# A change to a kernel

A Trainium2 kernel in raw Bass. Each change is traced through the code before it is run; then its result is given, and at the end why.

## The inputs

From the reference program:

~~~python
D_MODEL = 1024
BATCH = 1
SEQ = 512
DEPTH = 2
N_MIXERS = 2
N_CONV = (DEPTH + 1) // 2
N_ATTN = DEPTH // 2
CONV_WIDTH = 31
N_HEADS = 8
HEAD_DIM = D_MODEL // (2 * N_HEADS)
V_DIM = 2 * HEAD_DIM
Q_BLOCK = 128
NUM_BUCKETS = 32
MAX_EXACT = NUM_BUCKETS // 2
MAX_DISTANCE = 128
D_FF = int(math.ceil(8 * D_MODEL / 3 / 256) * 256)
PLE_DIM = 256
EPS = 1e-6
CHUNK = 64
A_HEADS = 8
A_HEAD_DIM = 64
A_WIDTH = A_HEADS * A_HEAD_DIM
IDX_HEADS = 8
IDX_DIM = 64
TOPK_MAX = 256
B_WIDTH = 512
B_GROUPS = 8
SHORT_CONV = 3
C_WIDTH = 512
POOL_WINDOWS = (2, 4, 8, 16)
C_GROUPS = len(POOL_WINDOWS)
C_GROUP_DIM = C_WIDTH // C_GROUPS
D_HEADS = 8
D_NOPE = 64
D_ROPE = 32
D_V = 64
Q_LORA = 384
KV_LORA = 256
ROPE_BASE = 10000.0
D_FF_2 = 2816
FFN_CONV = 3
LN_EPS = 1e-5
RMS_EPS = 1e-6
DN_ALPHA = (2 * DEPTH) ** 0.25
DN_BETA = (8 * DEPTH) ** -0.25
NEG = -1e30
EVEN_IN = sum(EVEN_SIZES)
EVEN_OUT = A_WIDTH + B_WIDTH
ODD_SIZES = (C_WIDTH, Q_LORA, KV_LORA, D_ROPE)
N_ODD = DEPTH // 2
def setup_inputs(seed=0):
    out = dict(first_inputs(seed))
    for name, value in second_inputs(seed + 1).items():
        if name != "x":
            out[name + "_2"] = value
    return out
def setup_inputs(seed=0):
    import zlib
    import numpy as np
    out = dict(_drawn_inputs(seed))
    spreads = {}
    factors = {'attn_lambda_k2': 2.992,
     'ple_norm_g': 3.713,
     'ada_b_2': 3.18,
     'ln_mix_g_2': 3.728,
     'ln_mix_b_2': 3.979,
     'ln_ffn_g_2': 3.982,
     'ln_ffn_b_2': 4.013,
     'q_norm_g_2': 8.0,
     'w_uq_2': 4.317,
     'kv_norm_g_2': 8.0}
    for name, (base, spread) in spreads.items():
        noise = np.random.default_rng([zlib.crc32(name.encode()), seed]).standard_normal(out[name].shape)
        drawn = base * np.exp(spread * noise) if base else spread * noise
        out[name] = __import__('jax').numpy.asarray(drawn.astype(out[name].dtype))
    for name, factor in factors.items():
        out[name] = (out[name] * factor).astype(out[name].dtype)
    return out
~~~

## The kernel

This version passes the check below. Parts that the changes do not touch are left out, as marked.

~~~python
import math
from contextlib import ExitStack
import concourse.bass as bass
import numpy as np
from concourse import mybir
F32 = mybir.dt.float32
F32R = mybir.dt.float32r
ALU = mybir.AluOpType
ACT = mybir.ActivationFunctionType
AX = mybir.AxisListType
P = 128
S = 512
D = 1024
DC = D // P
# ... lines 15 to 17 left out
HC = FC // 2
# ... lines 19 to 31 left out
QK_DIM = NOPE + ROPE
# ... lines 33 to 35 left out
BANKS = 4
# ... lines 37 to 45 left out
PARAM_AT, _n = {}, 0
for _name, _w in PARAM_WIDTHS:
    PARAM_AT[_name] = _n
    _n += _w
N_PARAMS = _n
# ... lines 51 to 67 left out
    stages, loads, tiles_after, split_no, width = {}, [], [], [], []
# ... lines 69 to 71 left out
        stages[name] = (len(loads), slots, tiles)
# ... lines 73 to 117 left out
class Step:
    def __init__(self, first, counter=None, unroll=0):
        self.first, self.counter, self.unroll = first, counter, unroll
    def at(self, f):
        if self.counter is None:
            return f(self.first)
        return f(self.first) + self.counter * (f(self.first + self.unroll) - f(self.first))
def run_steps(engine, n, body, unroll=4, peel=0, tail=0):
# ... lines 126 to 138 left out
        self.seen = {}
    def next(self, sem, n=1):
        self.seen[sem.name] = self.seen.get(sem.name, 0) + n
        return self.seen[sem.name]
    def take(self, sem, n):
        return self.next(sem, n) - n
class Chain:
    def __init__(self, engine, sem):
        self.engine, self.sem = engine, sem
        self.base = self.local = 0
        self.per, self.step_base = 0, 0
    def begin(self, per):
        self.base += self.local
        self.local, self.per = 0, per
    def step(self, st):
        assert self.local in (0, self.per), self.local
        self.local = 0
        self.step_base = st.at(lambda j: j * self.per)
    def end(self, n):
        assert self.local == self.per, self.local
        self.base += n * self.per
        self.local = self.step_base = 0
    def __call__(self, instruction, open_=0):
# ... lines 162 to 164 left out
def build(nc, a, out):
    stages, landed_due, tiles_after, split_no, slot_width, hi_free = plan_slots()
    n_slots = len(slot_width)
    with ExitStack() as ctx:
# ... lines 169 to 173 left out
        def sb(name, width, dt=F32):
            return region(width, (name, 0, width, dt))
        def sem(name):
            return ctx.enter_context(nc.semaphore(name))
        pairs = [region(SLOT, (f"weight_raw{s}", 0, SLOT, F32), (f"weight_lo{s}", 0, SLOT, F32R)) for s in range(RING)]
        raw, w_lo = [r for r, _ in pairs], [l for _, l in pairs]
        w_hi = [sb(f"weight_hi{s}", SLOT, F32R) for s in range(HI_RING)]
        h = sb("h", DC * S)
        u_hi, u_lo = sb("u_hi", DC * S, F32R), sb("u_lo", DC * S, F32R)
        act, act_hi, act_lo = region(FC * S, ("act", 0, FC * S, F32), ("act_hi", 0, HC * S, F32R),
                                     ("act_lo", HC * S, HC * S, F32R))
        arena = sb("arena", 8192)
        tmp = sb("tmp", 8 * S)
        par = sb("par", N_PARAMS)
        con = sb("con", N_CONSTS)
        p_sb, p_lo, p_hi = region(4 * S, ("p_sb", 0, 4 * S, F32), ("p_lo", 0, 2 * S, F32R), ("p_hi", 2 * S, 2 * S, F32R))
# ... lines 190 to 195 stand in the diff
            return t[:, c * S:(c + n) * S]
        def pcol(name, i=0):
            at = PARAM_AT[name] + i
            return par[:, at:at + 1]
        def pcol_at(name, st, f):
            if st.counter is None:
                return pcol(name, f(st.first))
            return par[:, bass.ds(st.at(lambda j: PARAM_AT[name] + f(j)), 1)]
        def chunk_at(t, st, f):
            if st.counter is None:
# ... lines 206 to 210 left out
        ident, flip, ones, ones64 = const("ident"), const("flip"), const("ones"), const("ones64")
        key_fold, chunkmask, ahead = const("key_fold"), const("chunkmask"), const("ahead")
        eps_rms, eps_ln = con[:, CONST_AT["eps"]:CONST_AT["eps"] + 1], con[:, CONST_AT["eps"] + 1:CONST_AT["eps"] + 2]
        sq = [chunk(tmp, 0), chunk(tmp, 1)]
        sum1, sum2 = chunk(tmp, 2), chunk(tmp, 3)
        rinv = [chunk(tmp, 4), chunk(tmp, 5)]
        act_tmp = [chunk(tmp, 6), chunk(tmp, 7)]
# ... lines 218 to 220 left out
        conv_out = arena[:, 0:DC * S]
# ... lines 222 to 258 left out
        def tap_diag(c, t):
            at = pe_base[c] + t
            src, at = (diag_early, at) if c < 5 else (diag_late, at - early_taps)
# ... lines 262 to 294 left out
        tile_used = sem("tile_used")
        h_ready = sem("h_ready")
        squared = sem("squared")
# ... lines 298 to 303 stand in the diff
        lat_ready = sem("lat_ready")
        key_turned = sem("key_turned")
# ... lines 306 to 308 left out
        rinv_done = sem("rinv_done")
        t_ready = sem("t_ready")
        hi_done = sem("hi_done")
        x_ready = sem("x_ready")
# ... lines 313 to 315 left out
        h_out = sem("h_out")
# ... lines 317 to 323 left out
        xn_ready = sem("xn_ready")
# ... lines 325 to 369 left out
        def _(sp):
# ... lines 371 to 377 left out
            def load(name, sources, unroll=4, only=None):
                k0, slots, _ = stages[name]
                def body(st):
                    s = (k0 + st.first) % RING
                    if k0 + st.first >= RING:
                        sp.wait_ge(tile_done, st.at(lambda j: tiles_after[k0 + j - RING]))
                    for dst, src in sources(st, raw[s]):
                        sp.dma_start(dst, src).then_inc(landed[s], 16)
# ... lines 386 to 399 left out
                def f(st, slot):
                    return [
                        (k_by(slot[:, 0:DC * P], DC, P), columns(wa, st, lambda j: at_a + j * P, P)),
                        (k_by(slot[:, DC * P:], kb, P), columns(wb, st, lambda j: at_b + j * P, P)),
                    ]
# ... lines 405 to 468 left out
            sp.wait_ge(tile_done, stages["e_out"][2] + 1)
# ... lines 470 to 482 left out
        def _(pe):
# ... lines 484 to 515 left out
                def body(st):
                    w = slot_of(name, st)
                    for i in range(2):
                        bank = open_tile(t0, st, 2, i)
                        for k in range(kc[i]):
                            mm = product(bank, cols(w, i, k), x[i](k), k == 0, k == kc[i] - 1)
                        mm.then_inc(tile_done, 1)
                    if behind:
                        behind(st.first)
# ... lines 525 to 552 left out
            def stage_down(name):
                t0 = stages[name][2]
                x0 = n.take(x_ready, HC)
                def body(st):
                    w = slot_of(name, st)
                    bank = open_tile(t0, st, 1, 0)
                    for k in range(HC):
                        if k in (0, HC - 1):
                            pe.wait_ge(x_ready, x0 + (HC - 1 if k == 0 else HC))
                        mm = product(bank, halves(w, lambda t: t[:, k * P:(k + 1) * P]),
                                     (chunk(act_hi, k), chunk(act_lo, k)), k == 0, k == HC - 1)
                    mm.then_inc(tile_done, 1)
                run_steps(pe, DC, body, 4)
            def rms_stat(adds=9):
# ... lines 567 to 577 stand in the diff
                for q in range(4):
                    mm = pe.matmul(ps[q * TURN:(q + 1) * TURN, 6, 0:48], const("fold"), rows[:, :, q], start=True, stop=True)
# ... lines 580 to 582 left out
                def body(st):
                    w = slot_of(name, st)
                    for i in range(2):
                        bank = open_tile(t0, st, 2, i)
                        for b in range(2):
                            for k in range(DC):
                                mm = product(bank[:, b * 256:(b + 1) * 256],
                                             halves(xu(k), lambda t: t[:, tok(2 * i + b)]),
                                             halves(w, lambda t: t[:, k * 256:(k + 1) * 256]), k == 0, k == DC - 1)
                        mm.then_inc(tile_done, 1)
                run_steps(pe, stages[name][1], body, 4)
            def attention(kind, behind_first=None):
# ... lines 595 to 598 left out
                    pe.wait_ge(tile_used, stages["e_out"][2] + BANKS)
                def score_tiles(g):
                    nonlocal item
                    for comp in range(C):
                        for b in range(NB):
# ... lines 604 to 612 left out
                            else:
                                seen = nk - 64
# ... lines 615 to 656 left out
            def qkv_attention():
                G = HEADS
                first = stages["qk0"][2]
                x0 = n.take(x_ready, DC)
                l0, s0, q0 = n.take(ln_done, G), n.take(scaled, 4 * G), n.take(squared, G)
# ... lines 662 to 780 left out
            pe.matmul(ps[:, 5, 0:2], ones[0:64, :], lam[0:64, 0:2], start=True, stop=True).then_inc(lam_mm, 1)
            rms_stat()
            def pe_taps(c):
# ... lines 784 to 788 left out
                for t in range(PE_TAPS[c]):
                    mm = pe.matmul(ps[:, 4 + c % 2], tap_diag(c, t), conv_in[c % 3][:, t:t + S], start=t == 0, stop=t == PE_TAPS[c] - 1)
# ... lines 791 to 797 stand in the diff
                    stage_gemm(f"up{i}{part}", wait=part == "a", stat=rms_stat if part == "a" else None)
                    stage_down(f"down{i}{part}")
# ... lines 800 to 837 left out
            pe.wait_ge(relu_done, n.seen["relu_done"])
            pe.wait_ge(tables_landed, 16)
            pe.wait_ge(rows_landed, 32 * HEADS)
# ... lines 841 to 851 stand in the diff
                    pe.matmul(ps[:, 4 if i < 3 else 5], ones, sq[i % 2], start=i in (0, 3), stop=i in (2, 4)).then_inc(stat_done, 1)
            def behind_input(j):
# ... lines 854 to 883 left out
            def pool_products():
# ... lines 885 to 889 left out
                    pe.matmul(bank, w[:, g * P:(g + 1) * P], pool_in[g][:, 16:], start=True, stop=True).then_inc(tile_done, 1)
                pe.wait_ge(tile_used, stages["o_out"][2] + BANKS)
# ... lines 892 to 902 stand in the diff
            link = Chain(dve, d_chain)
            ada_link = Chain(dve, ada_chain)
            items = [0]
            def read_tile(st, f):
                dve.wait_ge(tile_done, st.at(lambda j: f(j) + 1))
                return ps[:, f(st.first) % BANKS]
            def one_tile(t):
                return read_tile(Step(0), lambda _: t)
            def sums_begin(ln):
# ... lines 912 to 918 stand in the diff
                    dve.wait_ge(summed, st.at(lambda j: s0 + 2 + 2 * j))
                    dve.tensor_tensor(sum1, sum1, src, ALU.add).then_inc(summed, 1)
                dve.wait_ge(squared, st.at(lambda j: q0 + j + 1))
                if not ln:
                    dve.wait_ge(summed, st.at(lambda j: s0 + 1 + j))
                dve.tensor_tensor(sum2, sum2, sq[st.first % 2], ALU.add).then_inc(summed, 1)
            def low(t, hi, lo, count):
                dve.wait_ge(hi_done, count)
                dve.tensor_tensor(lo, t, hi.bitcast(F32), ALU.subtract).then_inc(x_ready, 1)
            def low_u(c, count, t=None):
                low(sq[c % 2] if t is None else t, chunk(u_hi, c), chunk(u_lo, c), count)
            def rms_apply(gain, gain_at):
                i0, x0 = n.take(hi_done, DC), n.take(x_ready, DC)
                n.take(t_ready, DC)
                dve.wait_ge(rinv_done, n.next(rinv_done))
                for c in range(DC + 1):
                    if c < DC:
                        if c >= 2 or x0:
                            dve.wait_ge(x_ready, x0 + max(c - 1, 0))
                        dve.scalar_tensor_tensor(sq[c % 2], chunk(h, c), pcol(gain, gain_at + c), rinv[0],
# ... lines 939 to 974 stand in the diff
                        g = mod[:, gate + st.first:gate + st.first + 1] if st.counter is None else \
                            mod[:, bass.ds(st.at(lambda j: gate + j), 1)]
                        if first:
                            t = act_tmp[st.first % 2]
                            link(dve.tensor_scalar(t, bank, g, None, ALU.mult))
                            dve.scalar_tensor_tensor(hc, hc, DN_ALPHA, t, ALU.mult, ALU.add).then_inc(tile_used, 1)
                        else:
                            dve.scalar_tensor_tensor(hc, bank, g, hc, ALU.mult, ALU.add).then_inc(tile_used, 1)
                        if sums:
                            dve.wait_ge(tile_used, st.at(lambda j: BANKS + t0 + j + 1))
                    elif bias is not None:
                        dve.scalar_tensor_tensor(hc, bank, pcol_at(bias, st, lambda j: j), hc,
                                                 ALU.add, ALU.add).then_inc(tile_used, 1)
                    elif scaled:
                        t = act_tmp[st.first % 2]
                        link(dve.tensor_tensor(t, bank, rinv[0], ALU.mult))
# ... lines 991 to 998 stand in the diff
                    i0, _ = n.take(hi_done, DC), n.take(x_ready, DC)
                    for c in range(DC):
                        dve.wait_ge(hi_done, i0 + c + 1)
                        dve.scalar_tensor_tensor(chunk(u_lo, c), chunk(h, c), pcol(gain[0], gain[1] + c), chunk(u_hi, c).bitcast(F32),
                                                 ALU.mult, ALU.subtract).then_inc(x_ready, 1)
                    sums_add(Step(DC - 1), base, chunk(h, DC - 1), ln)
                elif between:
# ... lines 1006 to 1014 stand in the diff
                acc = ada_acc
                for kk in range(2):
# ... lines 1017 to 1020 left out
                    else:
                        ada_link(dve.scalar_tensor_tensor(acc, ada_slot[kk], by, acc, ALU.mult, ALU.add))
                    dve.sem_inc(ada_used, 1)
                if s == 3:
# ... lines 1025 to 1031 left out
                    dve.tensor_reduce(rows, ada_turned.rearrange("p (b n) -> p b n", n=TURN), AX.X, ALU.add).then_inc(ada_fold, 1)
            def up_stage(i, part):
                t0 = stages[f"up{i}{part}"][2]
                a0, y0, i0, x0 = [n.take(s_, HC) for s_ in (act_done, t_ready, hi_done, x_ready)]
# ... lines 1036 to 1039 left out
                def body(st):
                    ada_link.step(st)
                    bank = read_tile(st, lambda j: t0 + 2 * j)
                    dve.tensor_tensor(act_tmp[st.first % 2], bank, rinv[0], ALU.mult).then_inc(gate_scaled, 1)
                    ada_step(i, st, jj)
                    bank = read_tile(st, lambda j: t0 + 2 * j + 1)
                    dve.wait_ge(act_done, st.at(lambda j: a0 + j + 1))
                    t = sq[st.first % 2]
                    dve.wait_ge(x_ready, st.at(lambda j: x0 + j))
                    dve.tensor_tensor(t, act_tmp[st.first % 2], bank, ALU.mult).then_inc(t_ready, 1)
                    dve.wait_ge(t_ready, st.at(lambda j: y0 + j + 1))
                    dve.sem_inc(tile_used, 2)
                    low(t, chunk_at(act_hi, st, lambda j: j), chunk_at(act_lo, st, lambda j: j), st.at(lambda j: i0 + j + 1))
# ... lines 1053 to 1058 left out
            def up_conv_stage(i, layer, part):
                t0 = stages[f"up{i}{part}"][2]
                a0, i0, x0 = n.take(act_done, 3 * HC), n.take(hi_done, HC), n.take(x_ready, HC)
# ... lines 1062 to 1083 left out
            def ple_stage(i, sums):
# ... lines 1085 to 1087 left out
                if sums:
                    base = sums_begin(False)
                link.begin(1)
                def body(st):
                    link.step(st)
                    bank = read_tile(st, lambda j: t0 + 2 * j)
                    dve.tensor_tensor(act_tmp[st.first % 2], bank, rinv[0], ALU.mult).then_inc(gate_scaled, 1)
                    if sums and st.first:
                        sums_add(Step(st.first - 1), base, chunk(h, st.first - 1), False)
                    bank = read_tile(st, lambda j: t0 + 2 * j + 1)
                    dve.wait_ge(act_done, st.at(lambda j: a0 + j + 1))
                    t = act_tmp[st.first % 2]
                    link(dve.tensor_tensor(t, t, bank, ALU.mult))
                    hc = chunk_at(h, st, lambda j: j)
                    dve.tensor_tensor(hc, hc, t, ALU.add).then_inc(tile_used, 2)
# ... lines 1103 to 1118 left out
            def qkv_attention():
# ... lines 1120 to 1122 left out
                i0 = n.take(hi_done, G)
# ... lines 1124 to 1128 left out
                r0, s0 = n.take(rinv_done, G), n.take(scaled, 4 * G)
# ... lines 1130 to 1205 left out
            def attention(kind, beside=None):
# ... lines 1207 to 1209 left out
                o0, s0 = n.take(o_done, G), n.take(scaled, 4 * G)
                n.take(squared, G if norm else 0)
                i0, x0 = [n.take(s_, G if norm else G // 2) for s_ in (hi_done, x_ready)]
# ... lines 1213 to 1292 left out
            base = sums_begin(False)
# ... lines 1294 to 1305 left out
            base = sums_begin(True)
# ... lines 1307 to 1317 left out
            def conv_taps(c):
# ... lines 1319 to 1337 left out
                if c == 0:
                    dve.wait_ge(pe_taps_done, 1)
                    link(dve.tensor_tensor(y, ps[:, 4], y, ALU.add))
                    dve.wait_ge(side_added, side_adds[1])
                    link(dve.tensor_tensor(y, y, side_acc[0], ALU.add))
                    dve.sem_inc(side_used, 1)
                dve.sem_inc(pe_taps_used, 1)
                dve.sem_inc(h_ready, 1)
            conv_gate(0)
            for c in range(DC):
                if c + 1 < DC:
# ... lines 1349 to 1358 stand in the diff
                    dve.wait_ge(bias_stored, 16)
                for part in "ab":
                    up_stage(i, part)
                    if part == "a":
                        dve.wait_ge(p_rounded, i + 1)
                        dve.tensor_tensor(p_lo[:], p_sb[:, 0:2 * S], p_hi[:].bitcast(F32), ALU.subtract).then_inc(p_ready, 1)
                    def late_steps(c):
                        if c in (1, 4):
                            ada_link.begin(0)
# ... lines 1368 to 1378 left out
            i0, _ = n.take(hi_done, DC), n.take(x_ready, DC)
# ... lines 1380 to 1428 left out
            for j in range(4):
# ... lines 1430 to 1432 left out
                dve.sem_inc(tile_used, 2)
                y = chunk(act, E_CV + j)
                link(dve.tensor_scalar(y, e_pad[:, 0:S], pcol("ev_conv_w", j * 3), None, ALU.mult))
                for t in (1, 2):
                    link(dve.scalar_tensor_tensor(y, e_pad[:, t:t + S], pcol("ev_conv_w", j * 3 + t), y, ALU.mult, ALU.add))
                topk_rounds(2)
            t0 = stages["e_gate"][2]
            for t in range(4):
                y = chunk(act, E_CV + t)
                link(dve.tensor_tensor(y, one_tile(t0 + t), y, ALU.mult))
                dve.sem_inc(tile_used, 1)
                dve.sem_inc(t_ready, 1)
            i0, _ = n.take(hi_done, 4), n.take(x_ready, 4)
# ... lines 1446 to 1458 stand in the diff
            for i in range(5):
                link(dve.tensor_copy(lat[i], one_tile(t0 + i)))
                dve.sem_inc(tile_used, 1)
            dve.wait_ge(tables_landed, 32)
            link(dve.tensor_tensor(key_parts, one_tile(t0 + 5), rope_tab[:, S:2 * S], ALU.mult))
            dve.sem_inc(tile_used, 1)
            dve.sem_inc(key_turned, 1)
            sums_of = [tmp[:, 2 * S:2 * S + POOLW], tmp[:, 6 * S:6 * S + POOLW]]
            first = small[:, 0:16]
            def pool_input(g):
                link(dve.memset(pool_in[g][:, 0:16], 0.0))
                link(dve.tensor_copy(pool_in[g][:, 16:], one_tile(stages["o_in"][2] + 6 + g)))
                dve.sem_inc(tile_used, 1)
            def pool_means(g):
                win = WINDOWS[g]
                src, k = pool_in[g], 1
                while k < win:
# ... lines 1476 to 1478 left out
                    src, k = dst, 2 * k
# ... lines 1480 to 1509 left out
            for hd in range(HEADS):
                link(dve.tensor_copy(act[0:NOPE, (8 + hd) * S:(9 + hd) * S], one_tile(t0 + hd)[0:NOPE]))
                dve.sem_inc(tile_used, 1)
# ... lines 1513 to 1515 left out
            for b in range(NB):
                link(dve.tensor_copy(chunk(v_sb, b), one_tile(t0 + HEADS + b)))
                dve.sem_inc(tile_used, 1)
            dve.sem_inc(odd_ready, 1)
            i0, _ = n.take(hi_done, 4), n.take(x_ready, 4)
            n.take(t_ready, 4)
            def pooled(g):
                if g == 0:
                    t0 = stages["o_pool"][2]
                    for i in range(4):
                        dve.tensor_scalar(pool_in[i][:, 16:], one_tile(t0 + i), pcol("pool_scale", i), None, ALU.mult).then_inc(t_ready, 1)
                    dve.wait_ge(t_ready, n.seen["t_ready"])
                    dve.sem_inc(tile_used, 4)
                if g in (2, 3):
                    for i in (2 * g - 4, 2 * g - 3):
# ... lines 1531 to 1541 stand in the diff
            def low_halves(name, first, last):
                k0 = stages[name][0]
                def body(st):
                    j = first + st.first
                    at = lambda x: k0 + first + x
                    r, width = (k0 + j) % RING, slot_width[k0 + j]
                    pool.wait_ge(w_rounded, st.at(lambda x: split_no[at(x)]))
                    pool.tensor_tensor(w_lo[r][:, 0:width], raw[r][:, 0:width], w_hi[(k0 + j) % HI_RING][:, 0:width].bitcast(F32),
                                       ALU.subtract).then_inc(w_ready, 1)
                run_steps(pool, last - first, body, 4, tail=1 if name == "o_in" else 0)
# ... lines 1552 to 1580 left out
            for name, (_, slots, _) in stages.items():
# ... lines 1582 to 1599 left out
                elif name in ("e_out", "o_out"):
                    low_halves(name, 0, 2)
                    normalise({"e_out": "dsa", "o_out": "mla"}[name])
# ... lines 1603 to 1606 left out
        def _(sc):
            n = Tally()
            link = Chain(sc, a_chain)
            def tile_ready(st, f):
# ... lines 1611 to 1621 stand in the diff
                else:
                    for c in range(DC):
                        body(Step(c))
            def split(k):
                st, f = (Step(0), lambda _: k) if isinstance(k, int) else k
# ... lines 1627 to 1633 left out
                sc.activation(w_hi[slot % HI_RING][:, 0:width], raw[slot % RING][:, 0:width], ACT.Copy).then_inc(w_rounded, 1)
# ... lines 1635 to 1637 left out
            def high(dst, src):
                sc.activation(dst, src, ACT.Copy).then_inc(hi_done, 1)
            def ln_table_ahead():
                sc.preload_act_table_set("natural_log")
            def residual(name, ln, per=2, gain=None):
# ... lines 1643 to 1650 left out
                else:
                    s0 = n.take(summed, 9)
# ... lines 1653 to 1665 left out
                if gain is not None:
                    link.begin(0)
                    sc.wait_ge(stat_done, n.next(stat_done))
# ... lines 1669 to 1672 left out
            def inverse_root(src, scale, eps, to, done=rinv_done, mark=None):
                link(sc.activation(to, src, ACT.Ln, bias=eps, scale=scale))
                if mark is not None:
                    sc.sem_inc(mark, 1)
                sc.activation(to, to, ACT.Exp, scale=-0.5).then_inc(done, 1)
            def rms():
                link.begin(0)
                sc.wait_ge(stat_done, n.next(stat_done))
                inverse_root(ps[:, 4], 1.0 / D, eps_rms, rinv[0])
                n.take(x_ready, DC)
# ... lines 1683 to 1697 stand in the diff
                n.next(x_ready)
                sc.activation(sq[c % 2], src, func, bias=bias, scale=scale)
# ... lines 1700 to 1714 stand in the diff
                    bank = tile_ready(st, lambda j: t0 + 2 * j + which)
                    sc.wait_ge(tile_used, st.at(lambda j: BANKS + t0 + 2 * j - 2))
                    bias = pcol_at("conv_b_pw1", st, lambda j: DC + j) if biased else con[:, CONST_AT["zero"]:CONST_AT["zero"] + 1]
                    sc.activation(act_tmp[st.first % 2], bank, func, bias=bias).then_inc(act_done, 1)
                return body
            def scaled_gates(func, count):
                a0 = n.take(gate_scaled, count)
                def body(st):
                    sc.wait_ge(gate_scaled, st.at(lambda j: a0 + j + 1))
                    t = act_tmp[st.first % 2]
                    sc.activation(t, t, func).then_inc(act_done, 1)
# ... lines 1726 to 1742 left out
                def body(st):
                    gate(st)
                    split_after(name, st)
                    sc.wait_ge(t_ready, st.at(lambda j: y0 + j + 1))
                    high(chunk_at(act_hi, st, lambda j: j), sq[st.first % 2])
                    if part == "a" or st.first < HC - 1:
                        ada_load(i, st, jj)
# ... lines 1750 to 1758 left out
                def body(st):
                    for k, (y, at) in enumerate([(act_tmp[st.first % 2], z), (rinv[st.first % 2], FC + z)]):
                        bank = tile_ready(st, lambda j: t0 + 2 * j + k)
                        tap = pcol_at("ffn_conv_w", st, lambda j: layer * 132 + (at + j) * 3 + 2)
                        sc.activation(y, bank, ACT.Copy, scale=tap).then_inc(act_done, 1)
                    split_after(name, st)
                    sc.wait_ge(h_ready, st.at(lambda j: h0 + j + 1))
                    y = rinv[st.first % 2]
                    sc.activation(y, y, ACT.Silu).then_inc(act_done, 1)
                    sc.wait_ge(t_ready, st.at(lambda j: y0 + j + 1))
                    high(chunk_at(act_hi, st, lambda j: j), sq[st.first % 2])
# ... lines 1770 to 1816 left out
            def qkv_attention():
# ... lines 1818 to 1840 left out
                for i in range(G + 3):
# ... lines 1842 to 1878 left out
                    if i < G:
                        for t in range(2):
                            sc.activation(rinv[t], rinv[t], ACT.Exp, scale=-0.5).then_inc(qk_root, 1)
                    if 0 <= i - 3 < G:
                        root = chunk(act, 8 + i - 3)
                        sc.activation(root, root, ACT.Exp, scale=-0.5).then_inc(rinv_done, 1)
# ... lines 1885 to 1889 left out
            sc.activation(cond, par[:, PARAM_AT["c"]:PARAM_AT["c"] + DC], ACT.Silu).then_inc(cond_ready, 1)
            sc.wait_ge(lam_mm, 1)
            sc.activation(lam[:, 2:4], ps[:, 5, 0:2], ACT.Exp).then_inc(lam_exp, 1)
            ln_table_ahead()
            sc.wait_ge(x_landed, 16 * DC)
            squares(lambda st: None, h, False, loop=False)
            split(0)
# ... lines 1897 to 1903 stand in the diff
                sc.activation(sq[c % 2], chunk(conv_out, c), ACT.Square).then_inc(squared, 1)
            for c in range(DC):
# ... lines 1906 to 1912 left out
                for i in range(SIDE_TAPS[c]):
                    tap = pcol("conv_dw_w", c * CONV + CONV - SIDE_TAPS[c] + i)
                    x = conv_in[c % 3][:, CONV - SIDE_TAPS[c] + i:CONV - SIDE_TAPS[c] + i + S]
                    m = side_adds[c] + i - 1
                    if i == 0:
                        if c >= 2:
                            sc.wait_ge(side_used, c - 1)
                        sc.activation(side_acc[c % 2], x, ACT.Identity, bias=pcol("conv_dw_b", c), scale=tap).then_inc(side_ready, 1)
                        continue
                    if m >= 3:
                        sc.wait_ge(side_added, m - 2)
# ... lines 1924 to 1930 stand in the diff
                swiglu(i, "a")
                sc.wait_ge(p_landed, 16 * (i + 1))
                sc.activation(p_hi[:], p_sb[:, 0:2 * S], ACT.Copy).then_inc(p_rounded, 1)
# ... lines 1934 to 1938 left out
                residual(f"down{i}b", False, 1, gain=("ple_norm_g", i * DC))
# ... lines 1940 to 1946 left out
                s0 = n.take(summed, 9)
# ... lines 1948 to 1984 left out
            for t in range(4):
                bank = tile_ready(Step(0), lambda _: stages["e_v"][2] + t)
                sc.activation(vv[:, 2 * (t % 2):2 * (t % 2) + 2, t // 2 * 256:(t // 2 + 1) * 256],
                              bank.rearrange("p (b n) -> p b n", b=2), ACT.Copy).then_inc(tile_used, 1)
                sc.wait_ge(tile_used, BANKS + stages["e_v"][2] + t + 1)
                sc.sem_inc(even_copied, 1)
# ... lines 1991 to 1994 left out
            for j in range(4):
                bank = tile_ready(Step(0), lambda _: t0 + 2 * j)
                sc.wait_ge(tile_used, BANKS + t0 + 2 * j - 2)
                sc.activation(act_tmp[j % 2], bank, ACT.Copy).then_inc(act_done, 1)
                split_after("e_conv", Step(j))
            splits("e_gate")
            sc.wait_ge(tile_done, stages["e_out"][2])
            n.take(x_ready, 4)
            for t in range(4):
                sc.wait_ge(t_ready, n.next(t_ready))
# ... lines 2005 to 2016 stand in the diff
            def lat_square(i):
                sc.wait_ge(tile_used, BANKS + t0 + i + 1)
                if i >= 2:
                    sc.wait_ge(stat_done, st0 + i - 1)
                sc.activation(sq[i % 2], lat[i], ACT.Square).then_inc(squared, 1)
# ... lines 2022 to 2029 left out
            sc.wait_ge(stat_done, st0 + 3)
            inverse_root(ps[:, 4], 1.0 / QL, eps_rms, rinv[0])
            sc.wait_ge(stat_done, st0 + 5)
            inverse_root(ps[:, 5], 1.0 / KVL, eps_rms, rinv[1])
            sc.wait_ge(key_folded, 1)
            for hd in range(HEADS):
                sc.activation(act[NOPE:P, (8 + hd) * S:(9 + hd) * S], ps[NOPE:P, 6], ACT.Copy).then_inc(key_copied, 1)
            split(stages["o_out"][0])
            split(stages["o_out"][0] + 1)
            y0, x0 = n.take(t_ready, 4), n.take(x_ready, 4)
            def pooled(g):
                if g in (1, 2):
                    for i in (2 * g - 2, 2 * g - 1):
                        sc.wait_ge(t_ready, y0 + i + 1)
# ... lines 2044 to 2055 stand in the diff
    ones64 = (p[:, None] // 64 == p[None, :] // 64).astype(np.float32)
    half = ROPE // 2
# ... lines 2058 to 2063 left out
    cols = [ident, ident[::-1], np.ones((P, P), np.float32), ones64, key_fold, chunkmask, ahead,
# ... lines 2065 to 2071 left out
    scale = np.float32(QK_DIM ** -0.5)
# ... lines 2073 to 2149 left out
~~~

## The check

Each version is built for the chip and then run in the instruction-level simulator with its race detector on. The run must end, and the outputs must be finite and agree with the reference within bounds. A version can fail by a data race, a semaphore race, a deadlock, NaN or inf, wrong values, a read of memory that it has not written, or a refusal by the build. The simulator fills memory that was never written with NaN and refuses most reads of bytes that still belong to an earlier tile.

## Change 1, to the kernel above

~~~diff
--- before.py
+++ after.py
@@ -190,6 +190,7 @@
         mod = sb("mod", 96)
         small = sb("small", 64)
         ada_rows = sb("ada_rows", 6 * D // TURN)
+        norm_gain, norm_shift = sb("norm_gain", 3 * DC), sb("norm_shift", 3 * DC)
         ps = ctx.enter_context(nc.psum_tensor("ps", [P, 8, S], F32))
         bias_rows = nc.dram_tensor("bias_rows", [HEADS, 640], F32).ap()
         def chunk(t, c, n=1):
@@ -298,6 +299,10 @@
         summed = sem("summed")
         stat_done = sem("stat_done")
         mean_done = sem("mean_done")
+        sums_ready = sem("sums_ready")
+        var_stat = sem("var_stat")
+        h_new = sem("h_new")
+        gains_ready = sem("gains_ready")
         odd_ready, index_ready = sem("odd_ready"), sem("index_ready")
         even_copied, rows_landed = sem("even_copied"), sem("rows_landed")
         index_copied, index_turned = sem("index_copied"), sem("index_turned")
@@ -567,11 +572,17 @@
                 n.take(squared, DC)
                 pe.wait_ge(summed, n.next(summed, adds))
                 pe.matmul(ps[:, 4], ones, sum2, start=True, stop=True).then_inc(stat_done, 1)
-            def ln_stat():
-                n.take(squared, DC)
-                pe.wait_ge(summed, n.next(summed, 18))
-                pe.matmul(ps[:, 4], ones, sum1, start=True, stop=True).then_inc(stat_done, 1)
-                pe.matmul(ps[:, 5], ones, sum2, start=True, stop=True).then_inc(stat_done, 1)
+            def ln_stat(last_chunk, chunk_made):
+                pe.wait_ge(sums_ready, n.next(sums_ready))
+                pe.matmul(ps[:, 4], ones, sum1, start=True, stop=False)
+                chunk_made()
+                pe.matmul(ps[:, 4], ones, last_chunk, start=False, stop=True).then_inc(stat_done, 1)
+                pe.wait_ge(sums_ready, n.next(sums_ready))
+                pe.matmul(ps[:, 5], ones, sum2, start=True, stop=False)
+                pe.wait_ge(squared, n.next(squared, DC))
+                pe.matmul(ps[:, 5], ones, sq[1], start=False, stop=True).then_inc(var_stat, 1)
+            def residual_stat(name):
+                ln_stat(chunk(h, DC - 1), lambda: pe.wait_ge(tile_used, BANKS + stages[name][2] + DC))
             def mod_vector():
                 pe.wait_ge(ada_summed, n.next(ada_summed))
                 rows = ada_rows.rearrange("p (c q) -> p c q", q=4)
@@ -791,7 +802,7 @@
                 mm.then_inc(pe_taps_done, 1)
             stage_gemm("pw1", behind=lambda c: pe_taps(c - 1) if c else None)
             pe_taps(DC - 1)
-            ln_stat()
+            ln_stat(chunk(conv_out, DC - 1), lambda: pe.wait_ge(h_ready, DC))
             stage_gemm("pw2")
             for i in range(2):
                 for part in "ab":
@@ -841,11 +852,11 @@
             pe.wait_ge(even_copied, 20)
             attention("dsa")
             stage_gemm("e_out", order=(4, 5, 6, 7, 0, 1, 2, 3))
-            ln_stat()
+            residual_stat("e_out")
             for part in "ab":
                 stage_gemm(f"up2{part}", wait=part == "a")
                 stage_down(f"down2{part}")
-            ln_stat()
+            residual_stat("down2b")
             def lat_stats(chunks):
                 for i in chunks:
                     pe.wait_ge(squared, n.next(squared))
@@ -892,11 +903,11 @@
             pe.wait_ge(odd_ready, 1)
             attention("mla", pool_products)
             stage_gemm("o_out")
-            ln_stat()
+            residual_stat("o_out")
             for part in "ab":
                 stage_gemm(f"up3{part}", wait=part == "a")
                 stage_down(f"down3{part}")
-            ln_stat()
+            residual_stat("down3b")
         @block.vector
         def _(dve):
             n = Tally()
@@ -912,7 +923,7 @@
                 dve.memset(sum2, 0.0).then_inc(summed, 1)
                 if ln:
                     dve.memset(sum1, 0.0).then_inc(summed, 1)
-                return n.take(summed, 18 if ln else 9), n.take(squared, DC)
+                return n.take(summed, 16 if ln else 9), n.take(squared, DC)
             def sums_add(st, base, src, ln):
                 s0, q0 = base
                 if ln:
@@ -939,36 +950,56 @@
                                                  ALU.mult, ALU.mult).then_inc(t_ready, 1)
                     if c >= 1:
                         low_u(c - 1, i0 + c)
-            def ln_apply(src, gain, gain_at, last=False):
-                mean, var = sum1, sum2
+            def ln_apply(src, last=False):
+                var, root, full = sum2, ps[:, 6], ps[:, 7]
                 i0 = n.take(hi_done, 0 if last else DC)
                 n.take(x_ready, 0 if last else DC)
+                def centre(c):
+                    link(dve.scalar_tensor_tensor(chunk(src, c), ps[:, 4], -1.0 / D, chunk(src, c), ALU.mult, ALU.add))
+                def operand_low(c):
+                    dve.wait_ge(hi_done, i0 + c + 1)
+                    dve.tensor_tensor(chunk(u_lo, c), full, chunk(u_hi, c).bitcast(F32), ALU.subtract).then_inc(x_ready, 1)
                 dve.wait_ge(mean_done, n.next(mean_done))
-                link(dve.tensor_tensor(rinv[1], mean, mean, ALU.mult))
+                centre(0)
+                centre(1)
+                dve.wait_ge(var_stat, n.next(var_stat))
                 link(dve.scalar_tensor_tensor(var, ps[:, 5], 1.0 / D, rinv[1], ALU.mult, ALU.subtract))
                 link(dve.tensor_scalar(var, var, 0.0, None, ALU.max))
                 dve.sem_inc(var_done, 1)
+                centre(2)
+                centre(3)
                 dve.wait_ge(rinv_done, n.next(rinv_done))
-                for c in range(DC + 1):
-                    if c < DC:
-                        t = act_tmp[c % 2]
-                        if c >= 2:
-                            if last:
-                                dve.wait_ge(h_out, c - 1)
-                            else:
-                                dve.wait_ge(hi_done, i0 + c - 1)
-                        link(dve.tensor_tensor(t, chunk(src, c), mean, ALU.subtract))
-                        dve.scalar_tensor_tensor(t, t, pcol(gain, gain_at + c), rinv[0],
-                                                 ALU.mult, ALU.mult).then_inc(xn_ready, 1)
-                    if c >= 1 and not last:
-                        low_u(c - 1, i0 + c)
+                for c in range(DC):
+                    dve.tensor_tensor(chunk(src, c), chunk(src, c), root, ALU.mult).then_inc(xn_ready, 1)
+                    if c + 4 < DC:
+                        centre(c + 4)
+                    if c and not last:
+                        operand_low(c - 1)
+                if not last:
+                    operand_low(DC - 1)
+            def mixer_gains():
+                for i, (name, at, sh) in enumerate((("ln_mix", 0, 24), ("ln_ffn", 0, 48), ("ln_mix", DC, 72))):
+                    cut_ = slice(i * DC, (i + 1) * DC)
+                    col = lambda s: par[:, PARAM_AT[f"{name}_{s}"] + at:PARAM_AT[f"{name}_{s}"] + at + DC]
+                    scale_cols, shift_cols = mod[:, sh + 8:sh + 16], mod[:, sh:sh + 8]
+                    link(dve.tensor_tensor(norm_gain[:, cut_], col("g"), scale_cols, ALU.mult))
+                    link(dve.tensor_tensor(norm_shift[:, cut_], col("b"), scale_cols, ALU.mult))
+                    link(dve.tensor_tensor(norm_shift[:, cut_], norm_shift[:, cut_], shift_cols, ALU.add))
+                dve.sem_inc(gains_ready, 1)
             def residual(name, bias=None, gate=None, first=True, sums=True, scaled=False, gain=None, between=None):
                 t0 = stages[name][2]
                 ln = gate is not None
-                base = sums_begin(ln) if sums else None
+                base = sums_begin(False) if sums and not ln else None
+                if ln and sums:
+                    q0 = n.take(squared, DC)
+                    n.take(summed, DC - 1)
+                    sum_in = [ps[:, 6], ps[:, 7]]
+                if ln and first and name != "e_out":
+                    dve.wait_ge(h_new, n.next(h_new, DC))
                 link.begin(1 if (ln and first) or scaled else 0)
                 def body(st):
-                    link.step(st)
+                    if not (ln and sums):
+                        link.step(st)
                     bank = read_tile(st, lambda j: t0 + j)
                     hc = chunk_at(h, st, lambda j: j)
                     if ln:
@@ -991,8 +1022,24 @@
                         dve.tensor_tensor(hc, t, hc, ALU.add).then_inc(tile_used, 1)
                     else:
                         dve.tensor_tensor(hc, bank, hc, ALU.add).then_inc(tile_used, 1)
-                    if sums and not (gain and st.first == DC - 1):
+                    if ln and sums:
+                        sums_in_psum(st.first, hc)
+                    elif sums and not (gain and st.first == DC - 1):
                         sums_add(st, base, hc, ln)
+                def sums_in_psum(c, hc):
+                    for k, src in ((0, hc), (1, sq[c % 2])):
+                        if c == DC - 1:
+                            return
+                        if k:
+                            dve.wait_ge(squared, q0 + c + 1)
+                        if c == 0:
+                            link(dve.tensor_copy(sum_in[k], src))
+                        else:
+                            link(dve.tensor_tensor((sum1, sum2)[k] if c == DC - 2 else sum_in[k], sum_in[k], src, ALU.add))
+                        if k:
+                            dve.sem_inc(summed, 1)
+                        if c == DC - 2:
+                            dve.sem_inc(sums_ready, 1)
                 if gain:
                     for c in range(DC):
                         body(Step(c))
@@ -1006,9 +1053,15 @@
                     for c in range(DC):
                         body(Step(c))
                         between(c)
+                elif ln and sums:
+                    for c in range(DC):
+                        link.begin(0)
+                        body(Step(c))
+                    link.begin(0)
                 else:
                     run_steps(dve, DC, body, 4)
-                link.end(DC)
+                if not (ln and sums):
+                    link.end(DC)
             def ada_step(layer, st, jj):
                 first = jj(st.first)
                 s = first % 4
@@ -1349,10 +1402,12 @@
                     conv_gate(c + 1)
                 if c:
                     sums_add(Step(c - 1), base, chunk(conv_out, c - 1), True)
+                if c == DC - 1:
+                    dve.wait_ge(summed, n.seen["summed"])
+                    dve.sem_inc(sums_ready, 2)
                 conv_taps(c)
-            sums_add(Step(DC - 1), base, chunk(conv_out, DC - 1), True)
             link.begin(0)
-            ln_apply(conv_out, "conv_ln_g", 0)
+            ln_apply(conv_out)
             residual("pw2", bias="conv_b_pw2", gain=("ffn_norm_g", 0))
             for i in range(2):
                 if i == 0:
@@ -1446,13 +1501,14 @@
             n.take(t_ready, 4)
             for t in range(4):
                 low_u(4 + t, i0 + t + 1, chunk(act, E_CV + t))
+            mixer_gains()
             attention("dsa")
             residual("e_out", gate=16)
-            ln_apply(h, "ln_mix_g", 0)
+            ln_apply(h)
             for part in "ab":
                 up_conv_stage(2, 0, part)
                 residual(f"down2{part}", gate=40, first=part == "a", sums=part == "b")
-            ln_apply(h, "ln_ffn_g", 0)
+            ln_apply(h)
             link.begin(0)
             n.take(squared, 5)
             t0 = stages["o_in"][2]
@@ -1531,11 +1587,11 @@
                         low_u(i, i0 + i + 1, pool_in[i][:, 16:])
             attention("mla", pooled)
             residual("o_out", gate=48 + 16)
-            ln_apply(h, "ln_mix_g", DC)
+            ln_apply(h)
             for part in "ab":
                 up_conv_stage(3, 1, part)
                 residual(f"down3{part}", gate=48 + 40, first=part == "a", sums=part == "b")
-            ln_apply(h, "ln_ffn_g", DC, last=True)
+            ln_apply(h, last=True)
         @block.gpsimd
         def _(pool):
             inverses = [0]
@@ -1611,11 +1667,11 @@
                 sc.wait_ge(tile_done, st.at(lambda j: f(j) + 1))
                 return ps[:, f(st.first) % BANKS]
             def squares(wait, src, ln, loop=True):
-                s0 = n.take(summed, 18 if ln else 9)
+                s0 = n.take(summed, DC - 1 if ln else 9)
                 def body(st):
                     wait(st)
                     if loop or st.first >= 2:
-                        sc.wait_ge(summed, st.at(lambda j: s0 + (2 * j if ln else j)))
+                        sc.wait_ge(summed, st.at(lambda j: s0 + (j - 1 if ln else j)))
                     sc.activation(sq[st.first % 2], chunk_at(src, st, lambda j: j), ACT.Square).then_inc(squared, 1)
                 if loop:
                     run_steps(sc, DC, body, 4)
@@ -1683,15 +1739,29 @@
                 for c in range(DC):
                     sc.wait_ge(t_ready, n.next(t_ready))
                     high(chunk(u_hi, c), sq[c % 2])
-            def ln(eps, finish, last=False):
+            def ln(eps, src, func, gain, shift, then=None, last=False):
                 link.begin(0)
-                sc.wait_ge(stat_done, n.next(stat_done, 2))
-                sc.activation(sum1, ps[:, 4], ACT.Copy, scale=1.0 / D).then_inc(mean_done, 1)
+                sc.wait_ge(stat_done, n.next(stat_done))
+                sc.activation(rinv[1], ps[:, 4], ACT.Square, scale=1.0 / D).then_inc(mean_done, 1)
                 sc.wait_ge(var_done, n.next(var_done))
-                inverse_root(sum2, 1.0, eps, rinv[0])
+                link(sc.activation(sum2, sum2, ACT.Ln, bias=eps))
+                sc.activation(ps[:, 6], sum2, ACT.Exp, scale=-0.5).then_inc(rinv_done, 1)
+                x0 = n.take(x_ready, 0 if last else DC)
                 for c in range(DC):
                     sc.wait_ge(xn_ready, n.next(xn_ready))
-                    finish(c, act_tmp[c % 2])
+                    x = chunk(src, c)
+                    if last:
+                        sc.activation(x, x, func, bias=shift(c), scale=gain(c)).then_inc(h_out, 1)
+                        continue
+                    link(sc.activation(chunk(u_hi, c), x, func, bias=shift(c), scale=gain(c)))
+                    if c:
+                        sc.wait_ge(x_ready, x0 + c)
+                    sc.activation(ps[:, 7], x, func, bias=shift(c), scale=gain(c)).then_inc(hi_done, 1)
+                    if then and 1 <= c <= 4:
+                        then(c - 1)
+                if then:
+                    for c in range(4, DC):
+                        then(c)
             def operand(c, src, func, bias, scale=1.0):
                 if c >= 2:
                     sc.wait_ge(x_ready, n.seen.get(x_ready.name, 0) - 1)
@@ -1700,15 +1770,13 @@
                 sc.activation(chunk(u_hi, c), src, func, bias=bias, scale=scale).then_inc(hi_done, 1)
             def to_mixer(c, sh, scl):
                 operand(c, chunk(h, c), ACT.Identity, mod[:, sh + c:sh + c + 1], mod[:, scl + c:scl + c + 1])
-            def dn_finish(shift_name, at, sh, scl):
-                def f(c, xn):
-                    hc = chunk(h, c)
-                    if sh is None:
-                        sc.activation(hc, xn, ACT.Identity, bias=pcol(shift_name, at + c)).then_inc(h_out, 1)
-                    else:
-                        link(sc.activation(hc, xn, ACT.Identity, bias=pcol(shift_name, at + c)))
-                        to_mixer(c, sh, scl)
-                return f
+            def mixer_ln(i, name, at):
+                column = lambda t: lambda c: t[:, i * DC + c:i * DC + c + 1]
+                def new_h(c):
+                    sc.activation(chunk(h, c), chunk(h, c), ACT.Identity, bias=pcol(f"{name}_b", at + c), scale=pcol(f"{name}_g", at + c)).then_inc(h_new, 1)
+                if i == 0:
+                    sc.wait_ge(gains_ready, 1)
+                ln(eps_ln, h, ACT.Identity, column(norm_gain), column(norm_shift), new_h)
             def gates(name, func, which, biased=False):
                 t0 = stages[name][2]
                 def body(st):
@@ -1897,7 +1965,7 @@
             split(1)
             rms()
             sigmoid = gates("pw1", ACT.Sigmoid, 1, biased=True)
-            s0 = n.take(summed, 18)
+            s0 = n.take(summed, 16)
             def conv_square(c):
                 sc.wait_ge(h_ready, n.next(h_ready))
                 sc.wait_ge(summed, s0 + 2 * c)
@@ -1924,7 +1992,7 @@
                     sc.activation(side_prod[m % 3], x, ACT.Copy, scale=tap).then_inc(side_ready, 1)
             conv_square(DC - 2)
             conv_square(DC - 1)
-            ln(eps_rms, lambda c, xn: operand(c, xn, ACT.Silu, pcol("conv_ln_b", c)))
+            ln(eps_rms, conv_out, ACT.Silu, lambda c: pcol("conv_ln_g", c), lambda c: pcol("conv_ln_b", c))
             residual("pw2", False, gain=("ffn_norm_g", 0))
             for i in range(2):
                 ada_load(i, Step(0), lambda j: j)
@@ -2005,12 +2073,12 @@
                 high(chunk(u_hi, 4 + t), chunk(act, E_CV + t))
             attention("dsa")
             residual("e_out", True)
-            ln(eps_ln, dn_finish("ln_mix_b", 0, 24, 32))
+            mixer_ln(0, "ln_mix", 0)
             conv_taps(2, 0, "a")
             splits("down2a")
             conv_taps(2, 0, "b")
             residual("down2b", True, 1)
-            ln(eps_ln, dn_finish("ln_ffn_b", 0, 48, 48 + 8))
+            mixer_ln(1, "ln_ffn", 0)
             link.begin(0)
             t0 = stages["o_in"][2]
             st0 = n.take(stat_done, 5)
@@ -2044,12 +2112,12 @@
                         high(chunk(u_hi, i), pool_in[i][:, 16:])
             attention("mla", pooled)
             residual("o_out", True)
-            ln(eps_ln, dn_finish("ln_mix_b", DC, 48 + 24, 48 + 32))
+            mixer_ln(2, "ln_mix", DC)
             conv_taps(3, 1, "a")
             splits("down3a")
             conv_taps(3, 1, "b")
             residual("down3b", True, 1)
-            ln(eps_ln, dn_finish("ln_ffn_b", DC, None, None))
+            ln(eps_ln, h, ACT.Identity, lambda c: pcol("ln_ffn_g", DC + c), lambda c: pcol("ln_ffn_b", DC + c), last=True)
 def constant_arrays():
     p = np.arange(P)
     ident = np.eye(P, dtype=np.float32)
~~~

### Trace

1. Hunks in order.
 - Adds `norm_gain`, `norm_shift` (24 fp32 columns each).
 - Adds semaphores `sums_ready`, `var_stat`, `h_new`, `gains_ready`.
 - PE: `ln_stat` now accumulates two matmuls in bank 4 (sum1, last chunk) and two in bank 5 (sum2, `sq[1]`). It waits on `sums_ready` and `squared`; its `n.next(summed, 18)` is gone.
 - PE callers: conv, e_out, down2b, o_out, down3b.
 - DVE `sums_begin`: 16 for ln. `ln_apply` centres in place, uses banks 4, 5, 6, 7, and reads `rinv[1]`. `mixer_gains` is new.
 - DVE `residual`: sums in banks 6 and 7, ending in sum1/sum2, with 7 `summed` increments and `sums_ready`.
 - DVE conv loop: the last `sums_add` becomes `sem_inc(sums_ready, 2)`.
 - ACT: `squares` counts, `ln` writes u_hi and bank 7, root goes to bank 6, `mixer_ln` rewrites h and signals `h_new`, conv `s0` takes 16.

2. Conv statistics. Can PE overwrite bank 4 while DVE still reads tap sums? `pe_taps(6)` used bank 4 and `pe_taps(7)` bank 5. `sums_ready` rises only after `dve.wait_ge(summed, n.seen["summed"])`, which follows `sums_add(Step(6))`, an add that depends on the finished chunk 6. Bank 4 is then free. Both increments come at once, but the bank 5 matmul sits behind `pe.wait_ge(h_ready, DC)`, and the eighth `h_ready` follows conv_taps(7). Closed, as far as the printed body of conv_taps shows.

3. `squared` on PE: the first rms_stat takes 8, and ln_stat waits for 16. Conv squares bring it to 16, and chunk 7's square sits in sq[1] (7 % 2). Correct. The conv_square(7) wait is s0+14: two memsets plus two adds for each of chunks 0..5 give 14, so sq[1] of chunk 5 is consumed. Correct.

4. Conv `ln_apply` and `ln`. ACT reads bank 4 before `mean_done`, and DVE centres after it, so ACT and DVE do not meet in bank 4. PE writes bank 5 until `var_stat`, and DVE then reads it. ACT writes bank 6 before `rinv_done`. Bank 7 trip c waits for x_ready x0+c, which is operand_low(c-1). DVE operand_low(c-1) waits for hi_done i0+c, given by ACT trip c-1. At c=1, ACT needs xn_ready(1) and low(0), and DVE emits xn(1), centre(5), low(0). No cycle; at c=7 the final low(7) needs hi_done 8, which ACT gives after low(6). Each DVE operation has at most one PSUM tensor input, which the Trainium skill's PSUM page allows. The matmul pairs open with start=True in separate banks.

5. Counts on `summed`. Increments by DVE: the first rms pass gives 1 memset + 8 adds = 9. The conv pass gives 2 memsets + 7×2 adds = 16, total 25. The pw2 residual's rms pass gives 9, total 34.
 - DVE tally: 9, then take 16, then 9: consistent.
 - ACT tally: 9, `n.take(summed, 16)`, then `n.take(summed, 9)`: consistent.
 - PE tally: the first `rms_stat()` runs `n.next(summed, 9)` = 9. The new `ln_stat` holds only `n.next(sums_ready)` twice and `n.next(squared, DC)`, with no take of `summed`. `stage_gemm("pw2")` follows directly. The rms_stat passed to up0a then runs `pe.wait_ge(summed, n.next(summed, 9))` = 18.
 In the old code this tally was 9+18+9 = 36 against 36 actual increments. Now the wait is 18 where 34 is needed, and the semaphore may already stand at 25 before pw2 begins.

6. Question: does another wait order up0a's `pe.matmul(ps[:, 4], ones, sum2, ...)` behind the last addition to sum2? The stage is called with `wait=part == "a"`; the wait's body is left out, and x_ready is its likely subject. In the gain branch of the pw2 residual, DVE issues all eight `u_lo` operations with `.then_inc(x_ready, 1)` and only afterwards `sums_add(Step(DC - 1), base, chunk(h, DC - 1), ln)`. Even x_ready at its full count therefore precedes the last `tensor_tensor(sum2, sum2, sq[1], ALU.add)`.
 Could tile waits help? DVE's up_stage begins with `tensor_tensor(act_tmp, bank, rinv[0])`, and rinv[0] comes from ACT's Ln/Exp of bank 4, so the stat matmul must be issued before DVE releases any up0a tile. No `tile_used` from up0a can order it. The tiles of pw2 itself are released before the last sum is added. Nothing printed places the read after the write.

7. Consequence: PE reads sum2 while DVE may still write it. The engines run independently, and the Trainium skill's overview calls unsynchronised concurrent access to one memory a hazard. The two accesses touch the same SBUF bytes with no edge between them, so the race detector sees it whatever the values. If the matmul ran early, the sum of squares would also lack a chunk and rinv[0] would be off, a later symptom. The lag of 16 persists at the following rms_stat calls of up1a and the ple stages.

8. Later mixers. `residual("e_out")`: 7 `summed` increments. ACT square j waits s0+j-1; for j=2 that is 1, after sq[0] was added. For j=7 it is 6, after chunk 5. Correct. Last chunk: PE waits `tile_used >= BANKS + t0 + 8`, which is after the DVE write of h chunk 7. `sums_ready` comes twice at c=6, each after a `link`ed add into sum1 or sum2. Correct.

9. Banks 6 and 7 in residual versus `ln`: ACT writes bank 6 after `var_done`, which follows DVE's last sum there. `new_h` covers c-1 = 0..3 inside the loop and 4..7 after it, each once. The in-place h write follows both ACT reads of that chunk. The next first residual waits `h_new` by 8: down2a, o_out and down3a match mixer_ln 0, 1 and 2. `norm_gain` is written before `gains_ready`, and ACT waits for it at i == 0. No fault found there.

10. Weighing. The chain tallies, new banks and new gains hold where printed. The PE tally of `summed` is certain from contiguous printed lines: 18 waited, 34 required, at up0a, well before the mixers. No deadlock arises from a wait that is too low. The increments come from one engine in order, so the fault is the unordered access to sum2 rather than a semaphore race. The forecast is a data race between DVE's add into sum2 and PE's statistic matmul.

Verdict before the run: it fails with a data race (chance of passing: 4 in 100).

### Result

The version failed with a data race.

~~~text
RaceCondition: Single-core race (core 0)
READ(tmp_66) without proper synchronization with prior op WRITE(tmp_66) which is DVE instruction #259, but this READ is only synchronized with DVE instructions through #256.
Prior Instruction I-10862 : DVE TensorTensor wait:S[summed]>=33 out=[dt.float32@tmp_66_set+1536:[[4096, 128], [1, 512]]] in=[dt.float32@tmp_66_set+1536:[[4096, 128], [1, 512]], dt.float32@tmp_66_set+512:[[4096, 128], [1, 512]]] op=AluOpType.add  update:S[summed]++1
Current Instruction I-1502 :  PE Matmult wait:S[summed]>=18 out=[dt.float32@ps_set+2048:[[4096, 128], [1, 512]]] in=[dt.float32@tmp_66_set+1536:[[4096, 128], [1, 512]], dt.float32@con_68_set+256:[[995, 128], [1, 128]]] start_tensor_calc=True stop_tensor_calc=True tile_size=(128, 128) tile_position=(0, 0)  update:S[stat_done]++1
~~~

## Trying a fix

Step 5 found this: PE's `summed>=18` is that tally without the conv pass's 16, while DVE #259's addition waits for 33 and makes 34. The repair is to advance PE's tally by 16 there, and likewise by `DC - 1` in `residual_stat`.

~~~diff
--- before.py
+++ after.py
@@ -583,4 +583,5 @@
                 pe.matmul(ps[:, 5], ones, sq[1], start=False, stop=True).then_inc(var_stat, 1)
             def residual_stat(name):
+                n.take(summed, DC - 1)
                 ln_stat(chunk(h, DC - 1), lambda: pe.wait_ge(tile_used, BANKS + stages[name][2] + DC))
             def mod_vector():
@@ -803,4 +804,5 @@
             stage_gemm("pw1", behind=lambda c: pe_taps(c - 1) if c else None)
             pe_taps(DC - 1)
+            n.take(summed, 16)
             ln_stat(chunk(conv_out, DC - 1), lambda: pe.wait_ge(h_ready, DC))
             stage_gemm("pw2")
~~~

The wait at up0a becomes 9 + 16 + 9 = 34, which the last addition into `sum2` reaches, and later RMS passes keep the same offset. The takes only move a tally, so they add no instruction and no memory. DVE and ACT already count 16 and 7. The remaining risk is a second fault in the rewritten normalisation, around banks 6 and 7 or the in-place chunks, which this early race would have hidden. Chance of passing: 80 in 100.

The patched version passed the check.

The run confirms that the two `n.take` lines clear the race and that no second fault fails the check; the patched version was not run on a chip. The patch cures the fault and gives up nothing of the change. The take of 16 at the conv call corrects up0a's wait. That the later RMS passes keep the same offset rests partly on left-out PE lines; the passing run found no race there. The `DC - 1` take in `residual_stat` was not tested alone, and no later PE wait on `summed` is printed.

## Why change 1 failed

A wait on a running count covers the producer's last increment only if the waiter's tally includes every earlier increment, whether or not the waiter waited on each one. The rule follows from how `Tally.next` adds up its counts. Before the change, `n.next(summed, 18)` in `ln_stat` was both a wait and that advance; the change's `sums_ready` waits replaced only the wait. The Trainium skill's overview page says that engines run independently and that unsynchronised access is a real hazard, so a chip could read a partial sum (not run).

The trace in hindsight. The forecast was right. Step 5 decided it with its count of the tally, and step 6 named the exact pair. Step 2 rested on left-out lines of `conv_taps`. Step 6 guessed that the hidden `wait=` body uses `x_ready`, which the bound of #256 makes likely. Step 7's mention of "the ple stages" rested on PE code that is not printed. Step 10 overstated its ground: the lines behind the tally are not contiguous, since lines 784 to 788 and parts of `stage_gemm` are left out; the reported wait for 18 confirms the count. The result settles the doubt whether another wait orders the read: none does. The patched version keeps the new banks, gains and `h_new` order of steps 4, 8 and 9, so no fault there failed the check.

To carry over. When a wait is removed or replaced by one on another semaphore, check whether the removed call also advanced a software tally, and recount every later wait on the old semaphore against the increments still made.
